# A change to a kernel

A Trainium2 kernel in raw Bass. Each change is traced through the code before it is run; then its result is given, and at the end why.

## The inputs

From the reference program:

~~~python
D_MODEL = 2048
BATCH = 1
SEQ = 256
DEPTH = 2
GRID_W = 64
CTX_LEN = 256
HEAD_DIM = 128
A_Q_HEADS = 8
A_KV_HEADS = 2
B_Q_HEADS = 8
B_KV_HEADS = 2
WINDOW = 128
ATTN_BLOCK = 128
ROPE_THETA = 10000.0
AXIS_DIM = HEAD_DIM // 2
Q_WIDTH = (A_Q_HEADS + B_Q_HEADS) * HEAD_DIM
KV_WIDTH = (A_KV_HEADS + B_KV_HEADS) * HEAD_DIM
ATTN_IN_WIDTH = Q_WIDTH + 2 * KV_WIDTH
HYENA_ORDER = 2
HYENA_IN_WIDTH = (HYENA_ORDER + 1) * D_MODEL
SHORT_CONV = 3
FILTER_EMB = 33
FILTER_HIDDEN = 64
DECAY_TARGET = 1e-2
FAST_DECAY_PCT = 0.3
SLOW_DECAY_PCT = 1.5
MAX_DECAY = math.log(DECAY_TARGET) / FAST_DECAY_PCT
MIN_DECAY = math.log(DECAY_TARGET) / SLOW_DECAY_PCT
D_FF = 4 * D_MODEL
N_MOD = 6
N_ATTN_LAYERS = (DEPTH + 1) // 2
N_HYENA_LAYERS = DEPTH // 2
EPS = 1e-6
kernel_name = 'hybrid_swa_axial_hyena_dit_block'
_drawn_inputs = setup_inputs
def setup_inputs(seed: int = 0) -> dict:
    key = jax.random.key(seed)
    ks = iter(jax.random.split(key, 40))
    def nrm(shape, scale):
        return scale * jax.random.normal(next(ks), shape, jnp.float32)
    D = D_MODEL
    NA = N_ATTN_LAYERS
    NH = N_HYENA_LAYERS
    return {
        'x': nrm((BATCH, SEQ, D), 1.0),
        'c': nrm((BATCH, D), 1.0),
        'ctx': nrm((BATCH, CTX_LEN, D), 1.0),
        'c_ctx': nrm((D,), 1.0),
        'mod_w': nrm((DEPTH, D, N_MOD * D), 0.5 * D ** -0.5),
        'mod_b': nrm((DEPTH, N_MOD * D), 0.01),
        'norm_mix_g': 1.0 + nrm((DEPTH, D), 0.02),
        'norm_mlp_g': 1.0 + nrm((DEPTH, D), 0.02),
        'attn_w_in': nrm((NA, D, ATTN_IN_WIDTH), D ** -0.5),
        'attn_w_out': nrm((NA, Q_WIDTH, D), Q_WIDTH ** -0.5),
        'attn_sink': nrm((NA, A_Q_HEADS), 1.0),
        'attn_q_norm': 1.0 + nrm((NA, HEAD_DIM), 0.02),
        'attn_k_norm': 1.0 + nrm((NA, HEAD_DIM), 0.02),
        'hy_w_in': nrm((NH, D, HYENA_IN_WIDTH), D ** -0.5),
        'hy_b_in': nrm((NH, HYENA_IN_WIDTH), 0.01),
        'hy_conv_w': nrm((NH, SHORT_CONV, HYENA_IN_WIDTH), SHORT_CONV ** -0.5),
        'hy_conv_b': nrm((NH, HYENA_IN_WIDTH), 0.01),
        'hy_f_w1': nrm((NH, FILTER_EMB, FILTER_HIDDEN), FILTER_EMB ** -0.5),
        'hy_f_b1': nrm((NH, FILTER_HIDDEN), 0.1),
        'hy_f_freq1': 1.0 + nrm((NH, FILTER_HIDDEN), 0.02),
        'hy_f_w2': nrm((NH, FILTER_HIDDEN, FILTER_HIDDEN), FILTER_HIDDEN ** -0.5),
        'hy_f_b2': nrm((NH, FILTER_HIDDEN), 0.1),
        'hy_f_freq2': 1.0 + nrm((NH, FILTER_HIDDEN), 0.02),
        'hy_f_w3': nrm((NH, FILTER_HIDDEN, HYENA_ORDER * D), FILTER_HIDDEN ** -0.5),
        'hy_skip': nrm((NH, HYENA_ORDER, D), 0.5),
        'hy_w_out': nrm((NH, D, D), D ** -0.5),
        'hy_b_out': nrm((NH, D), 0.01),
        'mlp_w1': nrm((DEPTH, D, D_FF), D ** -0.5),
        'mlp_w2': nrm((DEPTH, D_FF, D), D_FF ** -0.5),
        'final_g': 1.0 + nrm((D,), 0.02),
    }
def setup_inputs(seed=0):
    import zlib
    import numpy as np
    out = dict(_drawn_inputs(seed))
    spreads = {}
    factors = {'norm_mix_g': 2.884,
     'norm_mlp_g': 4.523,
     'attn_sink': 64.0,
     'attn_q_norm': 8.0,
     'attn_k_norm': 8.0,
     'hy_b_in': 12.164,
     'hy_conv_b': 12.977,
     'hy_f_freq1': 4.704,
     'hy_f_freq2': 5.087,
     'hy_b_out': 200.0,
     'final_g': 24.79}
    for name, (base, spread) in spreads.items():
        noise = np.random.default_rng([zlib.crc32(name.encode()), seed]).standard_normal(out[name].shape)
        drawn = base * np.exp(spread * noise) if base else spread * noise
        out[name] = jnp.asarray(drawn.astype(out[name].dtype))
    for name, factor in factors.items():
        out[name] = (out[name] * factor).astype(out[name].dtype)
    return out
~~~

## The kernel

This version passes the check below. Parts that the changes do not touch are left out, as marked.

~~~python
import math
from contextlib import ExitStack
import numpy as np
import concourse.bass as bass
from concourse import mybir
P = 128
D = 2048
TOK = 256
KB = D // P
D_FF = 4 * D
GRID_W = 64
HEAD = 128
THETA = 10000.0
WINDOW = 128
EPS = 1e-6
# ... lines 16 to 21 left out
HID = 64
# ... lines 23 to 25 left out
NFREQ = 256
N_MOD = 6
UNIT_KB = 4
UNIT_COLS = 256
SLAB = 1024
# ... lines 31 to 36 stand in the diff
F32R = mybir.dt.float32r
ACT = mybir.ActivationFunctionType
ALU = mybir.AluOpType
AX = mybir.AxisListType
ds = bass.ds
VECS = {}
_at = 0
for _name, _n in (("c", KB), ("c_ctx", KB), ("mod_b", 2 * N_MOD * KB), ("mix_g", 2 * KB), ("mlp_g", 2 * KB),
# ... lines 45 to 49 left out
IDENT, SWAP, N_CONST = 0, P, 2 * P
COS, SIN, MASK, N_ROPE = 0, TOK, 2 * TOK, 2 * TOK + 2 * P
NO_SINK = -1e30
def constants():
    f32 = np.float32
    ident = np.eye(P, dtype=f32)
# ... lines 56 to 68 left out
    const = np.concatenate([ident, swap], 1)
# ... lines 70 to 84 left out
    deltas = np.abs(np.linspace(MIN_DECAY, MAX_DECAY, D))
    decay = np.exp(-offs[:, None] * deltas[None])[mirrored].reshape(2, P, 4, 512).transpose(2, 1, 0, 3)
    return {k: np.ascontiguousarray(v, dtype=f32) for k, v in
            (("const", const), ("rope", rope), ("fwd", fwd), ("back", back), ("feats", feats), ("decay", decay))}
def build(nc, a):
    stack = ExitStack()
    def sem(name):
        return stack.enter_context(nc.semaphore(name))
    def sb(name, shape, dt=F32, scope=None):
        return (scope or stack).enter_context(nc.sbuf_tensor(name, shape, dt))
    with stack:
# ... lines 96 to 98 left out
        mod = sb("mod", [P, 2 * N_MOD * KB])
        mod_ctx = sb("mod_ctx", [P, 2 * KB])
        silu = sb("silu", [P, 2 * KB])
        gain = sb("gain", [P, 2 * KB])
        gate_bias = sb("gate_bias", [P, KB])
        ones = sb("ones", [P, 1])
        mod_part = sb("mod_part", [P, 2, SLAB // P])
# ... lines 106 to 110 left out
        tok_sum, tok_rs = sb("tok_sum", [P, 4]), sb("tok_rs", [P, 4])
        tap_sums = sb("tap_sums", [P, 2 * KB])
# ... lines 113 to 118 left out
        acc = sb("acc", [P, 2, SLAB])
# ... lines 120 to 124 left out
        plain_taps = sum_sb[:].rearrange("p a b t -> p a (b t)")
        with ExitStack() as early:
            s = early
            hid_a, hid_k, hid_1 = (sb(n, [HID, TOK], scope=s) for n in ("hid_a", "hid_k", "hid_1"))
            hid_2 = sb("hid_2", [HID, TOK], scope=s)
            f_w = sb("f_w", [HID, 2 * HID + 4], scope=s)
            feats = sb("feats", [FILTER_EMB, TOK], scope=s)
            w3 = sb("w3", [HID, 2, 2, 512], scope=s)
            decay = sb("decay", [P, 2, 2, 512], scope=s)
            taps = sb("taps", [P, 2, 2, 512], scope=s)
            start_part = sb("start_part", [P, 2, 4 * SLAB // P], scope=s)
            spec = sb("spec", [P, 4, 512], scope=s)
            acc_odd = sb("acc_odd", [P, 2, SLAB], scope=s)
            rows = sb("rows", [2, SLAB], scope=s)
            sum_sq = sb("sum_sq", [P, 4, 2 * TOK], scope=s)
            fwd0 = sb("fwd0", [P, 2 * NFREQ], scope=s)
        lat = sb("lat", [P, KB, 2 * TOK], F32R)
        alt = sb("alt", [P, KB, 2 * TOK], F32R)
        with ExitStack() as s:
            hm = sb("hm", [P, 2, 4, TOK], scope=s)
            sq = sb("sq", [P, 2, 4, TOK], scope=s)
            xc = sb("xc", [P, KB, TOK], scope=s)
# ... lines 147 to 161 left out
        ps = stack.enter_context(nc.psum_tensor("ps", [P, 8, 512], F32))
        ps_all = ps[:].rearrange("p b n -> p (b n)")
        spec_dram = nc.dram_tensor("spec_dram", (8, P, 4, 512), F32, kind="Internal").ap()
        ident = const[:, IDENT:IDENT + P]
# ... lines 166 to 168 left out
        def vec(name, i=0, n=1):
            return vecs[:, ds(VECS[name] + i, n)]
        in_const, in_vecs, in_x, in_ctx = sem("in_const"), sem("in_vecs"), sem("in_x"), sem("in_ctx")
# ... lines 172 to 174 left out
        in_w3 = [sem("in_w3_0"), sem("in_w3_1")]
        in_decay = [sem("in_decay_0"), sem("in_decay_1")]
# ... lines 177 to 179 left out
        units_done = sem("units_done")
        lo_copied, psum_free = sem("lo_copied"), sem("psum_free")
        slabs_used, acc_ready = sem("slabs_used"), sem("acc_ready")
        start_landed = [sem(f"start_landed{j}") for j in range(START_RING)]
        start_free = [sem(f"start_free{j}") for j in range(START_RING)]
# ... lines 185 to 191 stand in the diff
        gains, normed, norm_hi, norm_ready = sem("gains"), sem("normed"), sem("norm_hi"), sem("norm_ready")
        spread, modulated, scaled = sem("spread"), sem("modulated"), sem("scaled")
        x_hi_added = sem("x_hi_added")
        squared, hidden_hi, hidden_ready = sem("squared"), sem("hidden_hi"), sem("hidden_ready")
        centred, tapped = sem("centred"), sem("tapped")
        hid_mm, hid_v, hid_sin = sem("hid_mm"), sem("hid_v"), sem("hid_sin")
        taps_mm, taps_plain, taps_ready = sem("taps_mm"), sem("taps_plain"), sem("taps_ready")
        spec_mm, spec_copied, spec_stored = sem("spec_mm"), sem("spec_copied"), sem("spec_stored")
# ... lines 200 to 228 left out
        half = SLAB // P
# ... lines 230 to 244 left out
        def sp_iter(e, T, w, row, col, i, sl, filters={}, k=None):
            for n in range(8):
                e.wait_ge(split_ready, 8 * T + n - 3)
                src = w[ds(row + (n % 4) * UNIT_KB * P, UNIT_KB * P), ds(col + (n // 4) * UNIT_COLS, UNIT_COLS)]
# ... lines 249 to 255 left out
        def sp_filter(e, s_):
            e.wait_ge(spec_v, 12 * s_ + 6)
            e.dma_start(h_spec[:], spec_dram[ds(s_, 1)].rearrange("a p f c -> (a p) f c")).then_inc(h_landed, 16)
        def value_unit(buf, n):
            return buf[:, n % RING].rearrange("p (k a) n -> p k (a n)", k=2)
        def sp_values(e, T, w, col, sl):
            for n in range(8):
                e.wait_ge(split_ready, 8 * T + n - 3)
                src = w[2 * n * P:2 * (n + 1) * P, col:col + 4 * HEAD]
# ... lines 265 to 268 left out
        def start_slot(j):
            j %= START_RING
            return slab[:, j] if j < RING else raw[:, j - RING].rearrange("p k n -> p (k n)")
# ... lines 272 to 336 left out
        def pe_close(e, sl_count, fin, bank, halves=(0, 1)):
# ... lines 338 to 371 left out
                ins = e.tensor_tensor(mod[:, ds(at, half)], mod_part[:, h], vec("mod_b", at, half), ALU.add)
# ... lines 373 to 377 left out
                ins = e.tensor_tensor(mod[:, ds(at, half)], ps[:, bank, h * half:(h + 1) * half], vec("mod_b", at, half),
                                      ALU.add)
# ... lines 380 to 507 left out
        def act_iter(e, T, prev, cur, ctx={}, stats=None, after_unit=None, start=0):
# ... lines 509 to 616 left out
        def dve_enter(e, T, prev, k, r, norm, before=None, behind=None, finish=None):
# ... lines 618 to 641 left out
        def dve_rsqrt(e, r, sums, n, scale, eps, out, *waits, temps=(rs_a, rs_r, rs_y, rs_t)):
            for w in waits:
                e.wait_ge(*w)
            A, R, Y, Tm = (t[:, 0:n] for t in temps)
            e.tensor_scalar(A, sums, scale, eps, ALU.mult, ALU.add).then_inc(rs_v, 1)
            e.wait_ge(rs_v, 6 * r + 1)
            e.reciprocal(R, A).then_inc(rs_v, 1)
            e.wait_ge(rs_root, r + 1)
            e.tensor_tensor(Tm, Y, Y, ALU.mult).then_inc(rs_v, 1)
            e.wait_ge(rs_v, 6 * r + 3)
            e.tensor_tensor(Tm, Tm, A, ALU.mult).then_inc(rs_v, 1)
            e.wait_ge(rs_v, 6 * r + 4)
            e.tensor_scalar(Tm, Tm, -0.5, 1.5, ALU.mult, ALU.add).then_inc(rs_v, 1)
            e.wait_ge(rs_v, 6 * r + 5)
            e.tensor_tensor(out, Y, Tm, ALU.mult).then_inc(rs_v, 1)
            e.wait_ge(rs_v, 6 * r + 6)
        def act_root(e, r, n, temps=(rs_a, rs_r, rs_y, rs_t)):
            e.wait_ge(rs_v, 6 * r + 2)
            e.activation(temps[2][:, 0:n], temps[1][:, 0:n], ACT.Sqrt).then_inc(rs_root, 1)
# ... lines 661 to 665 left out
        def dve_normalise(e, k, src, gains_ap, shift_ap, dst, c):
            if c == 0:
                e.wait_ge(spread, max(k, 1))
            if k == 1:
                e.wait_ge(norm_ready, 4 + c)
            elif c >= 2:
                e.wait_ge(norm_ready, 4 * k + c - 1)
            e.tensor_tensor(norm_part(k, c), src[:, ds(4 * c, 4), :], factors(k),
                            ALU.mult).then_inc(normed, 1)
        def dve_norm_lo(e, k, src, gains_ap, shift_ap, dst, c):
            e.wait_ge(norm_hi, 4 * k + c + 1)
            e.tensor_tensor(dst[:, ds(4 * c, 4), TOK:2 * TOK], norm_part(k, c),
                            dst[:, ds(4 * c, 4), 0:TOK].bitcast(F32), ALU.subtract).then_inc(norm_ready, 1)
        def act_norm_hi(e, k, src, gains_ap, shift_ap, dst, c):
# ... lines 680 to 683 left out
            for kk in range(4):
                kb = ds(4 * c + kk, 1)
                ins = e.activation(h[:, kk], h[:, kk], ACT.Identity, bias=shift_ap[:, kb], scale=gains_ap[:, kb])
            ins.then_inc(modulated, 1)
            e.wait_ge(modulated, 4 * k + c + 1)
            e.activation(dst[:, ds(4 * c, 4), 0:TOK], h, ACT.Copy).then_inc(norm_hi, 1)
        def dve_gain(e, n, dst, scale_cols, g):
            e.scalar_tensor_tensor(dst, scale_cols, 1.0, g, ALU.add, ALU.mult).then_inc(gains, 1)
            e.wait_ge(gains, n)
        def mods(layer, s_):
            return mod[:, (layer * N_MOD + s_) * KB:(layer * N_MOD + s_ + 1) * KB]
        NORM_X = (0, x, gain[:, 0:KB], mods(0, 0), lat)
# ... lines 696 to 735 left out
        HB = SLAB // P
# ... lines 737 to 740 left out
        w_ff = D_FF // D
        block = stack.enter_context(nc.Block())
        @block.sync
        def _(e):
            e.dma_start(vecs[:], a["vecs"]).then_inc(in_vecs, 16)
            e.dma_start(f_w[:, :], a["f_w"]).then_inc(in_fw, 16)
            e.dma_start(feats[:], a["feats"]).then_inc(in_feats, 16)
# ... lines 748 to 769 stand in the diff
            sp_iter(e, T_K, a["attn_w_in"], 0, KV_COL, 0, SL_KV)
            e.wait_ge(norm_ready, 8)
            e.dma_start(rope[:], a["rope"]).then_inc(in_rope, 16)
            sp_values(e, T_V, a["attn_w_in"], KV_COL + KV_HEADS * HEAD, SL_KV)
            def swap_pair(p):
# ... lines 775 to 785 left out
            def woven_unit(m):
# ... lines 787 to 790 left out
                src = w[j * UNIT_KB * P:(j + 1) * UNIT_KB * P, col + g * UNIT_COLS:col + (g + 1) * UNIT_COLS]
                e.dma_start(raw[:, n % RING], src.rearrange("(k p) n -> p k n", p=P)
# ... lines 793 to 816 left out
            with e.Fori(2, 4) as i:
                sp_iter(e, T_OUT + i, a["attn_w_out"], 0, i * 512, i, SL_OUT)
            def mlp(layer, T, q_, sl_up, sl_down):
                sp_call(e, T, 4, a[f"mlp_w1_{layer}"], 0, q_ * D, sl_up)
                sp_call(e, T + 4, 4, a[f"mlp_w2_{layer}"], q_ * D, 0, sl_down)
            mlp(0, T_MLP0, 0, SL_UP0, sl_mlp0(0, 1))
            with e.Fori(1, w_ff) as q_:
                mlp(0, T_MLP0 + 8 * q_, q_, sl_mlp0(q_, 0), sl_mlp0(q_, 1))
            e.wait_ge(spec_stored, 9 * 16)
            for c in range(4):
                for k, part in enumerate((2, 0, 1)):
                    sp_iter(e, T_HY + 3 * c + k, a["hy_w_in"], 0, (c + part * 4) * 512, k, sl_hy(c) if k < 2 else None,
                            {(0, 4): 2 * c - 1, (1, 1): 0 if c == 0 else None, (2, 1): 2 * c if c else None}, k)
            for n in range(8):
                g, j = HOUT_ORDER[n]
                e.wait_ge(split_ready, 8 * T_HOUT + n - 3)
                src = a["hy_w_out"][j * UNIT_KB * P:(j + 1) * UNIT_KB * P, g * UNIT_COLS:(g + 1) * UNIT_COLS]
                e.dma_start(raw[:, n % RING], src.rearrange("(k p) n -> p k n", p=P)
# ... lines 835 to 838 left out
            with e.Fori(1, 4) as i:
                sp_iter(e, T_HOUT + i, a["hy_w_out"], 0, i * 512, i, SL_HOUT)
            mlp(1, T_MLP1, 0, SL_UP1, None)
            with e.Fori(1, w_ff) as q_:
                mlp(1, T_MLP1 + 8 * q_, q_, None, None)
            for c in range(4):
                e.wait_ge(normed, 4 * 5 + c + 1)
                e.dma_start(a["y"][:, 4 * c:4 * c + 4, :], (hm, sq)[c // 2][:, c % 2]).then_inc(stored[c], 16)
# ... lines 847 to 849 left out
        def _(e):
            e.sem_inc(units_done, 8)
            e.sem_inc(taps_mm, 4)
            e.sem_inc(mod_cols, 1)
# ... lines 854 to 860 left out
            e.wait_ge(silu_v, 3)
            e.wait_ge(in_fwd0, 16)
            e.wait_ge(in_const, 16)
            def pe_slab(c, r):
                j = PE_SLABS[r]
                e.wait_ge(start_landed[j % START_RING], 16 * (2 * c + j // START_RING + 1))
                pair = silu[:].rearrange("p (w k) -> p w k", w=2)[:, :, j]
                for b in range(2):
# ... lines 869 to 922 stand in the diff
            def under_values(n):
                if n == 1:
                    e.wait_ge(psum_free, 2 * (T_K + 1))
                if n in (1, 2):
                    pr = n - 1
                    e.wait_ge(b_scaled, 1 + pr)
                    for h in range(2):
                        mm = e.matmul(ps[:, 6 + pr, h * TOK:(h + 1) * TOK], swap,
                                      kt[:, 2 * pr + h, 0:TOK], start=True, stop=True)
                    mm.then_inc(k_swapped, 1)
                if n == 2:
                    for h in range(2):
                        for c in range(4):
                            e.wait_ge(k_squared, h + 1)
                            tb = h * 4 + c
                            mm = e.matmul(ps[:, 2, tb:tb + 1], k_sq[:, 2 * h + c // 2, (c % 2) * P:(c % 2 + 1) * P],
                                          ones[:, 0:1], start=True, stop=True)
                    mm.then_inc(kq_sums, 1)
                if n == 6:
                    e.wait_ge(rs_v, 6 * 2 + 6)
                    e.wait_ge(k_v, 4)
                    for h in range(2):
                        for c in range(4):
                            mm = e.matmul(ps[:, 6 + h, c * P:(c + 1) * P],
                                          rs_k[:, 4 * h + c:4 * h + c + 1].to_broadcast([P, P]),
                                          ident, start=True, stop=True)
                    mm.then_inc(k_spread, 1)
            pe_values(e, T_V, under_values)
            pe_close(e, M_ATT, FIN_KV, 3)
            def woven_unit(m):
                T, n = T_Q + m // 8, m % 8
                g, j = unit_of(T, n)
                if m == 4:
                    e.wait_ge(mod_ready, FIN_KV + 2)
# ... lines 957 to 962 left out
            def pe_step(s_):
# ... lines 964 to 973 left out
                if 3 <= s_ < 35:
# ... lines 975 to 979 left out
                    for kc in range(4):
                        mm = e.transpose(ps[:, 6, kc * P:(kc + 1) * P], probs[s_ % 3][:, kc * P:(kc + 1) * P], ident)
                    mm.then_inc(probs_turned, 1)
                p = pair_at(s_, 2)
                if p is not None and p >= 4:
                    e.wait_ge(q_squared, p - 3)
                    for h in range(2):
                        for tb in range(2):
                            at = 2 * h + tb
                            mm = e.matmul(ps[:, 2 * (p % 2), at:at + 1], lo_sum[:, p % 2, h, tb * P:(tb + 1) * P],
                                          ones[:, 0:1], start=True, stop=True)
                    mm.then_inc(kq_sums, 1)
# ... lines 992 to 1035 left out
            def turn(c, o, hf):
                e.wait_ge(folded[hf], 2 * c + o + 1)
                for tb in range(2):
                    for fb in range(2):
                        mm = e.transpose(ps[:, 5 + 2 * hf, tb * 256 + fb * P:tb * 256 + (fb + 1) * P],
                                         z_tok[:, hf, tb, fb * P:(fb + 1) * P], ident)
                mm.then_inc(turned, 1)
            def spectrum(c, o, hf):
                if c == 0 and o == 0:
                    e.wait_ge(in_fwd, 16)
                    e.wait_ge(mod_ready, FIN_HY + 1)
# ... lines 1047 to 1049 left out
                for f in range(4):
                    mm = e.matmul(ps[:, 4 + 2 * hf + f // 2, (f % 2) * 256:(f % 2 + 1) * 256],
                                  fwd[:, f * P:(f + 1) * P], z_tok[:, hf, SIDE[f], :], start=True, stop=True)
                mm.then_inc(z_spec, 1)
            def invert(c, o, hf):
# ... lines 1055 to 1057 left out
                for fb in range(2):
                    for f in range(4):
                        mm = e.matmul(ps[:, 4 + 2 * hf, fb * TOK:(fb + 1) * TOK],
                                      y_spec[:, hf, f, fb * P:(fb + 1) * P], back[:, f, :],
                                      start=(f == 0), stop=(f == 3))
                mm.then_inc(y_back, 1)
# ... lines 1064 to 1085 left out
            with e.Fori(1, 4) as i:
# ... lines 1087 to 1089 left out
            with e.Fori(1, w_ff - 1) as q_:
# ... lines 1091 to 1093 left out
        def _(e):
            e.sem_inc(hi_ready, 8)
            e.sem_inc(lo_copied, 2)
            e.sem_inc(spec_copied, 2)
            e.wait_ge(in_vecs, 16)
            e.activation(silu_e[:], vec("c", 0, 2 * KB), ACT.Exp, scale=-1.0).then_inc(silu_exp, 1)
            e.wait_ge(hid_v, 7)
# ... lines 1101 to 1107 stand in the diff
                        e.wait_ge(spec_mm, 4 * (2 * c + o) + f + 1)
                        e.activation(spec[:, f], ps[:, 2 + f % 2, :], ACT.Copy).then_inc(spec_copied, 1)
                        if f == 0:
# ... lines 1111 to 1127 stand in the diff
            for c in range(4):
                act_norm_hi(e, *NORM_X, c)
                if c < 2:
                    act_split(e, T_Q0, c + 2)
            act_iter(e, T_Q0, None, Queries(0), {5: 0, 7: 1}, start=4)
            act_root(e, 1, 32)
            act_iter(e, T_K, Queries(0), Keys(), {0: 2, 1: 3})
            def under_values(n):
                if n == 4:
                    e.wait_ge(psum_free, 2 * (T_K + 1))
                    for h in range(2):
                        e.activation(k_sq[:, 2 * h:2 * h + 2, :].rearrange("p a t -> p (a t)"), kt[:, 2 + h, :],
                                     ACT.Square).then_inc(k_squared, 1)
                if n == 6:
                    act_root(e, 2, 8)
            act_iter(e, T_V, Keys(), Values(), after_unit=under_values)
            def act_step(s_):
# ... lines 1145 to 1155 left out
                if s_ < 32:
                    e.wait_ge(row_max, s_ + 1)
                    m = sm[:, s_ % 2]
                    e.activation(probs[s_ % 3][:], ps[:, 4 + s_ % 2, :], ACT.Exp, bias=m[:, 0:1],
                                 scale=rs_q[:, s_:s_ + 1], accum_out=m[:, 1:2])
                    e.activation(m[:, 2:3], vec("sink", s_ // 2), ACT.Exp, bias=m[:, 0:1]).then_inc(exp_done, 1)
# ... lines 1162 to 1166 left out
                if p is not None and p >= 4:
                    e.wait_ge(psum_free, pair_done(p))
                    e.wait_ge(kq_sums, p - 3)
                    e.activation(lo_sum[:, p % 2], q_pair(p), ACT.Square).then_inc(q_squared, 1)
                p = pair_at(s_, 2)
                if p is not None and p >= 4:
                    act_root(e, p - 1, 4)
# ... lines 1174 to 1190 left out
            def mlps(layer, k):
                mlp(layer, 0, None)
                def before(q_):
# ... lines 1194 to 1261 left out
            def scale_last(c):
                e.wait_ge(squares, squares_before(5) + (5 if c == 3 else c + 1))
                for f in range(4 * c, 4 * c + 4):
                    xf = x[:, f]
                    ins = e.activation(xf, xf, ACT.Identity, scale=vec("final_g", f))
                ins.then_inc(scaled, 1)
# ... lines 1268 to 1273 left out
            act_root(e, 10, 2)
            scale_last(3)
        @block.vector
        def _(e):
            e.sem_inc(split_ready, 8)
            e.sem_inc(psum_free, 2)
            e.sem_inc(slabs_used, 4)
            for j in range(START_RING):
                e.sem_inc(start_free[j], 1)
            e.sem_inc(mod_ready, 1)
            e.sem_inc(taps_ready, 4)
            e.sem_inc(sq_summed, 2)
            e.sem_inc(start_summed, 1)
            e.sem_inc(spec_stored, 16)
            e.sem_inc(head_ready, 2)
            e.sem_inc(spec_v, 6)
            for hf in range(2):
                e.sem_inc(conv_v[hf], 1)
            e.memset(ones[:], 1.0).then_inc(started, 1)
            e.wait_ge(silu_exp, 1)
            e.tensor_scalar(silu_e[:], silu_e[:], 1.0, None, ALU.add).then_inc(silu_v, 1)
            e.wait_ge(silu_v, 1)
            e.reciprocal(silu[:], silu_e[:]).then_inc(silu_v, 1)
            e.wait_ge(silu_v, 2)
            e.tensor_tensor(silu[:], silu[:], vec("c", 0, 2 * KB), ALU.mult).then_inc(silu_v, 1)
            def hidden_arg(n, b, fr):
                e.wait_ge(hid_mm, n + 1)
                e.tensor_scalar(hid_a[:], ps[0:HID, n, 0:TOK], b, fr, ALU.add, ALU.mult).then_inc(hid_v, 1)
                e.wait_ge(hid_v, 7 * n + 1)
                e.tensor_scalar(hid_k[:], hid_a[:], 1.0 / (2.0 * math.pi), MAGIC, ALU.mult, ALU.add).then_inc(hid_v, 1)
                e.wait_ge(hid_v, 7 * n + 2)
                e.tensor_scalar(hid_k[:], hid_k[:], MAGIC, None, ALU.subtract).then_inc(hid_v, 1)
                parts = [6.28125, 0.0019340515136718750]
                parts.append(2.0 * math.pi - sum(parts))
                for m, part in enumerate(parts):
                    e.wait_ge(hid_v, 7 * n + 3 + m)
                    e.scalar_tensor_tensor(hid_a[:], hid_k[:], -part, hid_a[:], ALU.mult, ALU.add).then_inc(hid_v, 1)
                e.wait_ge(hid_v, 7 * n + 6)
                e.tensor_scalar(hid_a[:], hid_a[:], 3.1415925, -3.1415925, ALU.min, ALU.max).then_inc(hid_v, 1)
            e.wait_ge(in_fw, 16)
# ... lines 1314 to 1376 stand in the diff
            dve_iter(e, T_Q0, None, Queries(0), 0, None, None, {5: 0, 7: 1}, start=4)
            dve_rsqrt(e, 1, tap_sums[:], 32, 0.5, EPS, rs_filter[:], (rows_copied, 4))
            dve_iter(e, T_K, Queries(0), Keys(), 0, SL_KV, None, {0: 2, 1: 3})
            qn, kn = vec("q_norm"), vec("k_norm")
            sin_b = sin.rearrange("p (a t) -> p a t", a=1).to_broadcast([P, 2, TOK])
            cos_b = cos.rearrange("p (a t) -> p a t", a=1).to_broadcast([P, 2, TOK])
            def rotate_keys(dst, bank, n):
                e.tensor_tensor(k_sin, ps[:, bank, :].rearrange("p (a t) -> p a t", a=2), sin_b, ALU.mult)
                e.tensor_tensor(dst, dst, cos_b, ALU.mult).then_inc(k_v, 1)
                e.wait_ge(k_v, n + 1)
                e.tensor_tensor(dst, dst, k_sin, ALU.add).then_inc(k_v, 1)
                e.wait_ge(k_v, n + 2)
            def under_values(n):
                if n == 4:
                    e.tensor_scalar(neg_sink[:], vec("sink", 0, HEADS), -1.0, None, ALU.mult)
# ... lines 1392 to 1398 left out
                if n == 6:
                    dve_rsqrt(e, 2, ps[:, 2, 0:8], 8, 1.0 / HEAD, EPS, rs_k[:], (kq_sums, 1))
# ... lines 1401 to 1403 left out
            def rotate_pair(p):
# ... lines 1405 to 1409 left out
                e.tensor_tensor(q_pair(p), q_pair(p), turned_q, ALU.add).then_inc(q_v, 1)
                e.wait_ge(q_v, 3 * p + 3)
            def dve_step(s_):
                if s_ >= 6 and s_ % 2 == 0:
                    head = (s_ - 6) // 2
                    e.wait_ge(head_hi, head + 1)
                    e.tensor_tensor(alt[:, head, TOK:2 * TOK], ps[:, 7, 0:TOK],
                                    alt[:, head, 0:TOK].bitcast(F32), ALU.subtract).then_inc(head_ready, 1)
                if s_ < 32:
# ... lines 1419 to 1422 left out
                    if s_ < 16:
                        part = scores_s[:, (1 - s_ % 2) * P:(2 - s_ % 2) * P]
                        e.tensor_tensor(part, part, mask[:, s_ % 2, :], ALU.add).then_inc(scored_v, 1)
                        e.wait_ge(scored_v, scored(s_) + 1)
                    e.tensor_reduce(m[:, 3:4], scores_s, AX.X, ALU.max, negate=True).then_inc(scored_v, 1)
# ... lines 1428 to 1430 left out
                if 1 <= s_ < 33:
                    m = sm[:, (s_ - 1) % 2]
                    e.wait_ge(exp_done, s_)
                    e.tensor_tensor(m[:, 1:2], m[:, 1:2], m[:, 2:3], ALU.add).then_inc(scored_w, 1)
# ... lines 1435 to 1662 left out
~~~

## The check

Each version is built for the chip and then run in the instruction-level simulator with its race detector on. The run must end, and the outputs must be finite and agree with the reference within bounds. A version can fail by a data race, a semaphore race, a deadlock, NaN or inf, wrong values, a read of memory that it has not written, or a refusal by the build. The simulator fills memory that was never written with NaN and refuses most reads of bytes that still belong to an earlier tile. The race detector takes semaphore waits and drains, with what follows from them, as order. Queue order serves between TensorE's matmuls and transposes, except in the row-tile case below; on another engine it does not order a compute instruction's write after an earlier compute instruction's read, whatever the distance. It also counts as data races, when nothing orders them, two engines on one PSUM bank and 32-partition quadrant, reads included; two matmuls from different row tiles of one tiling mode into one bank and quadrant; and two Pool instructions in which different Q7 cores both read or both write the same 16 partitions, the cores being counted from each operand's start partition. A wait on an engine's compute instruction covers its earlier compute instructions. Most reads of SBUF or PSUM bytes last written under another tensor's name are refused, padding included.

## Change 1, to the kernel above

~~~diff
--- before.py
+++ after.py
@@ -31,6 +31,7 @@
 RING = 4
 PE_SLABS = (1, 3, 5, 7, 9, 11, 13, 14)
 SIDE = (0, 1, 1, 0)
+X_LOADS = {(0, 4): 0, (0, 7): 1, (0, 10): 2, (1, 4): 3, (1, 7): 4, (1, 10): 5, (2, 4): 6, (2, 7): 7}
 START_RING = 8
 MAGIC = 1.5 * 2.0 ** 23
 F32 = mybir.dt.float32
@@ -185,7 +186,8 @@
         rows_copied, start_turned, start_summed = sem("rows_copied"), sem("start_turned"), sem("start_summed")
         sq_summed, stat_summed, sq_added = sem("sq_summed"), sem("stat_summed"), sem("sq_added")
         mod_cols, mod_ready, mod_summed = sem("mod_cols"), sem("mod_ready"), sem("mod_summed")
-        started = sem("started")
+        started, sq_half, start_reduced = sem("started"), sem("sq_half"), sem("start_reduced")
+        start_done = sem("start_done")
         silu_exp, silu_v = sem("silu_exp"), sem("silu_v")
         squares, square_sums = sem("squares"), sem("square_sums")
         rs_v, rs_root = sem("rs_v"), sem("rs_root")
@@ -748,22 +750,21 @@
             e.dma_start(const[:], a["const"]).then_inc(in_const, 16)
             e.dma_start(fwd0[:], a["fwd"]).then_inc(in_fwd0, 16)
             e.wait_ge(started, 1)
-            with e.Fori(0, 2) as cc:
-                for par in range(2):
-                    c = 2 * cc + par
-                    for j in range(16):
-                        e.wait_ge(start_free[j % START_RING], 2 * c + j // START_RING + 1)
-                        e.dma_start(start_slot(j), a["mod_w"][0, j * P:(j + 1) * P, ds(c * SLAB, SLAB)]
-                                    ).then_inc(start_landed[j % START_RING], 16)
-                        if j == 1:
-                            e.wait_ge(taps_mm, 2 * c + 2)
-                            e.dma_start(w3[:, par], a["w3"][:, :, ds(512 * c, 512)]).then_inc(in_w3[par], 16)
-                            e.wait_ge(taps_ready, 2 * c + 2)
-                            e.dma_start(decay[:, par], a["decay"][ds(c, 1)].rearrange("a p t n -> (a p) t n")
-                                        ).then_inc(in_decay[par], 16)
-                        if j in (4, 7):
-                            name, dst, signal = (("x", x, in_x), ("ctx", xc, in_ctx))[j // 7]
-                            e.dma_start(dst[:, ds(4 * c, 4), :], a[name][:, ds(4 * c, 4), :]).then_inc(signal, 16)
+            for c in range(4):
+                for j in range(16):
+                    e.wait_ge(start_free[j % START_RING], 2 * c + j // START_RING + 1)
+                    e.dma_start(start_slot(j), a["mod_w"][0, j * P:(j + 1) * P, c * SLAB:(c + 1) * SLAB]
+                                ).then_inc(start_landed[j % START_RING], 16)
+                    if j == 1:
+                        e.wait_ge(taps_mm, 2 * c + 2)
+                        e.dma_start(w3[:, c % 2], a["w3"][:, :, 512 * c:512 * (c + 1)]).then_inc(in_w3[c % 2], 16)
+                        e.wait_ge(taps_ready, 2 * c + 2)
+                        e.dma_start(decay[:, c % 2], a["decay"][c]).then_inc(in_decay[c % 2], 16)
+                    if (c, j) in X_LOADS:
+                        m = X_LOADS[c, j]
+                        name, dst, signal = (("x", x, in_x), ("ctx", xc, in_ctx))[m % 2]
+                        part = slice(m // 2 * 4, m // 2 * 4 + 4)
+                        e.dma_start(dst[:, part, :], a[name][:, part, :]).then_inc(signal, 16)
             for j in range(START_RING):
                 e.wait_ge(start_free[j], 4 * 2 + 1)
             sp_iter(e, T_Q0, a["attn_w_in"], 0, 0, 0, None)
@@ -869,54 +870,70 @@
                     mm = e.matmul(ps[0:2, 4 + b, :], pair, start_slot(j)[:, b * 512:(b + 1) * 512],
                                   start=(r == 0), stop=(r == len(PE_SLABS) - 1))
                 mm.then_inc(start_free[j % START_RING], 1)
-            with e.Fori(0, 2) as cc:
-                for par in range(2):
-                    c = 2 * cc + par
-                    for o in range(2):
-                        if o == 0:
-                            e.wait_ge(start_summed, c + 1)
-                        pe_slab(c, 4 * o)
-                        if o == 0:
-                            e.wait_ge(in_w3[par], 16 * (cc + 1))
-                        e.wait_ge(taps_ready, 2 * c + o + 4)
-                        for tb in range(2):
-                            mm = e.matmul(ps[:, tb, :], hid_2[:, tb * P:(tb + 1) * P], w3[:, par, o, :],
-                                          start=True, stop=True)
-                        mm.then_inc(taps_mm, 1)
-                        pe_slab(c, 4 * o + 1)
-                        if o == 1:
-                            pe_slab(c, 6)
-                            pe_slab(c, 7)
-                        e.wait_ge(taps_ready, 2 * c + o + 5)
-                        e.wait_ge(spec_copied, 4 * (2 * c + o) + 2)
-                        for b in range(4):
-                            for tb in range(2):
-                                e.transpose(ps[:, 6 + b // 2, (b % 2) * TOK + tb * P:(b % 2) * TOK + (tb + 1) * P],
-                                            taps[:, o, tb, b * P:(b + 1) * P], ident)
-                        for f in range(4):
-                            e.wait_ge(spec_copied, 4 * (2 * c + o) + f + 1)
-                            e.matmul(ps[:, 2 + f % 2, :], fwd0[:, f * P:(f + 1) * P], taps[:, o, SIDE[f], :],
-                                     start=True, stop=True).then_inc(spec_mm, 1)
-                        if o == 0:
-                            pe_slab(c, 2)
-                            pe_slab(c, 3)
+            def pe_filter(c, o):
+                e.wait_ge(taps_ready, 2 * c + o + 5)
+                e.wait_ge(spec_copied, 4 * (2 * c + o) + 2)
+                if o == 0:
+                    e.wait_ge(start_summed, 2 * c + 1)
+                for b in range(4):
+                    for tb in range(2):
+                        e.transpose(ps[:, 6 + b // 2, (b % 2) * TOK + tb * P:(b % 2) * TOK + (tb + 1) * P],
+                                    taps[:, o, tb, b * P:(b + 1) * P], ident)
+                if c == 3 and o == 0:
+                    e.wait_ge(stat_summed, 1)
+                for f in range(4):
+                    e.wait_ge(spec_copied, 4 * (2 * c + o) + f + 1)
+                    e.matmul(ps[:, 2 + f % 2, :], fwd0[:, f * P:(f + 1) * P], taps[:, o, SIDE[f], :],
+                             start=True, stop=True).then_inc(spec_mm, 1)
+            def pe_start_close(c, w, bank):
+                e.wait_ge(start_free[15 % START_RING], 2 * c + 3)
+                if w == 0:
                     e.wait_ge(rows_copied, c + 1)
-                    e.wait_ge(start_free[15 % START_RING], 2 * c + 3)
-                    for w in range(2):
-                        for b in range(half):
-                            e.transpose(ps[:, 4 + 2 * w + b // 4, (b % 4) * P:(b % 4 + 1) * P],
-                                        (acc, acc_odd)[par][:, w, b * P:(b + 1) * P], ident)
+                    e.wait_ge(spec_copied, 4 * (2 * c + 2) + 2)
                     for b in range(half):
-                        mm = e.transpose(ps[:, 0, 2 * b:2 * b + 2], rows[:, b * P:(b + 1) * P], ident[0:2, 0:2])
-                    mm.then_inc(start_turned, 1)
-            e.wait_ge(sq_summed, 10)
+                        e.transpose(ps[:, 2, 2 * b:2 * b + 2], rows[:, b * P:(b + 1) * P], ident[0:2, 0:2])
+                else:
+                    e.wait_ge(start_reduced, 2 * c + 1)
+                for b in range(half):
+                    mm = e.transpose(ps[:, bank + b // 4, (b % 4) * P:(b % 4 + 1) * P],
+                                     (acc, acc_odd)[c % 2][:, w, b * P:(b + 1) * P], ident)
+                mm.then_inc(start_turned, 1)
             for c in range(4):
-                for b in range(4):
-                    mm = e.matmul(ps[:, 1, 4 * c + b:4 * c + b + 1], sum_sq[:, c, b * P:(b + 1) * P], ones[:, 0:1],
-                                  start=True, stop=True)
-            mm.then_inc(square_sums, 8)
-            e.wait_ge(start_summed, 5)
+                if c:
+                    e.wait_ge(rows_copied, c)
+                pe_slab(c, 0)
+                if c:
+                    pe_start_close(c - 1, 0, 6)
+                for o in range(2):
+                    if o == 1:
+                        pe_slab(c, 4)
+                    e.wait_ge(in_w3[c % 2], 16 * (c // 2 + 1))
+                    e.wait_ge(taps_ready, 2 * c + o + 4)
+                    for tb in range(2):
+                        mm = e.matmul(ps[:, tb, :], hid_2[:, tb * P:(tb + 1) * P], w3[:, c % 2, o, :],
+                                      start=True, stop=True)
+                    mm.then_inc(taps_mm, 1)
+                    pe_slab(c, 4 * o + 1)
+                    if o == 0:
+                        if c:
+                            pe_start_close(c - 1, 1, 6)
+                        pe_slab(c, 2)
+                    if c == 3 and o == 0:
+                        e.wait_ge(sq_summed, 10)
+                        for i in range(4):
+                            for b in range(4):
+                                mm = e.matmul(ps[:, 3, 4 * i + b:4 * i + b + 1], sum_sq[:, i, b * P:(b + 1) * P],
+                                              ones[:, 0:1], start=True, stop=True)
+                        mm.then_inc(square_sums, 8)
+                    pe_filter(c, o)
+                    if o == 0:
+                        pe_slab(c, 3)
+                pe_slab(c, 6)
+                pe_slab(c, 7)
+            e.wait_ge(spec_copied, 4 * 8 + 2)
             pe_spread(e, 0, 4)
+            pe_start_close(3, 0, 4)
+            pe_start_close(3, 1, 0)
             pe_iter(e, T_Q0, lat, lambda j: (norm_ready, 1 + j))
             e.wait_ge(mod_ready, 2)
             pe_iter(e, T_K, lat, lambda j: (norm_ready, 5 + j), alt)
@@ -1101,7 +1118,12 @@
             e.activation(hid_1[:], hid_a[:], ACT.Sin).then_inc(hid_sin, 1)
             e.wait_ge(hid_v, 14)
             e.activation(hid_2[:], hid_a[:], ACT.Sin).then_inc(hid_sin, 1)
-            with e.Fori(0, 4) as c:
+            def square_inputs(m):
+                e.wait_ge(sq_summed, m + 1)
+                src, landed = ((x, in_x), (xc, in_ctx))[m % 2]
+                e.wait_ge(landed, 16 * (m // 2 + 1))
+                e.activation(sq[:, m % 2], src[:, m // 2 * 4:m // 2 * 4 + 4, :], ACT.Square).then_inc(squares, 1)
+            for c in range(4):
                 for o in range(2):
                     e.wait_ge(spec_stored, 16 * (2 * c + o + 1))
                     for f in range(4):
@@ -1111,17 +1133,17 @@
                             for b in range(4):
                                 turned_taps = ps[:, 6 + b // 2, (b % 2) * TOK:(b % 2 + 1) * TOK]
                                 e.activation(turned_taps, turned_taps, ACT.Square,
-                                             accum_out=tap_sums[:, ds(o * KB + 4 * c + b, 1)])
+                                             accum_out=tap_sums[:, o * KB + 4 * c + b:o * KB + 4 * c + b + 1])
                     e.wait_ge(spec_copied, 4 * (2 * c + o) + 4 + 2)
-                    e.dma_start(spec_dram[ds(2 * c + o, 1)].rearrange("a p f c -> (a p) f c"), spec[:]
-                                ).then_inc(spec_stored, 16)
-                    if o == 0:
-                        e.wait_ge(sq_summed, 2 * c + 2)
-                        for k, (src, landed) in enumerate(((x, in_x), (xc, in_ctx))):
-                            e.wait_ge(landed, 16 * (c + 1))
-                            e.activation(sq[:, k], src[:, ds(4 * c, 4), :], ACT.Square).then_inc(squares, 1)
+                    e.dma_start(spec_dram[2 * c + o], spec[:]).then_inc(spec_stored, 16)
+                    if o == 0 and c < 3:
+                        square_inputs(3 * c)
+                    if o == 0 and c == 3:
+                        act_root(e, 0, 4)
+                e.wait_ge(start_free[PE_SLABS[-1] % START_RING], 2 * c + 3)
                 e.activation(rows[:].rearrange("w (b n) -> w b n", b=2), ps[0:2, 4:6, :], ACT.Copy).then_inc(rows_copied, 1)
-            act_root(e, 0, 4)
+                for m in range(3 * c + 1, min(3 * c + 3, 8)):
+                    square_inputs(m)
             e.wait_ge(spec_stored, 9 * 16)
             act_split(e, T_Q0, 0)
             act_split(e, T_Q0, 1)
@@ -1314,63 +1336,76 @@
             b1, fr1, b2, fr2 = (f_w[:, 2 * HID + n:2 * HID + n + 1] for n in range(4))
             hidden_arg(0, b1, fr1)
             hidden_arg(1, b2, fr2)
-            with e.Fori(0, 2) as cc:
-                for par in range(2):
-                    c = 2 * cc + par
-                    sums = (acc, acc_odd)[par]
-                    mine = [j for j in range(16) if j not in PE_SLABS]
-                    for r, j in enumerate(mine):
-                        if r in (1, 5):
-                            o = r // 5
-                            e.wait_ge(taps_mm, 2 * c + o + 5)
-                            e.wait_ge(in_decay[par], 16 * (cc + 1))
-                            e.tensor_tensor(plain_taps, ps[:, 0:2, :], decay[:, par], ALU.mult).then_inc(taps_plain, 1)
-                            e.wait_ge(taps_plain, 2 * c + o + 1)
-                            e.tensor_tensor(taps[:, o, 0], plain_taps[:, 0], plain_taps[:, 1], ALU.add)
-                            e.tensor_tensor(taps[:, o, 1], plain_taps[:, 0], plain_taps[:, 1],
-                                            ALU.subtract).then_inc(taps_ready, 1)
-                        e.wait_ge(start_landed[j % START_RING], 16 * (2 * c + j // START_RING + 1))
-                        s_ = start_slot(j)
-                        if r == 0:
-                            e.tensor_scalar(sums[:, 0], s_, silu[:, 0:1], None, ALU.mult).then_inc(acc_ready, 1)
-                            e.tensor_scalar(sums[:, 1], s_, silu[:, KB:KB + 1], None,
-                                            ALU.mult).then_inc(start_free[j % START_RING], 1)
-                        else:
-                            before = mine[r - 1]
-                            e.wait_ge(acc_ready, len(mine) * c + r)
-                            e.scalar_tensor_tensor(sums[:, 0], s_, silu[:, j:j + 1], sums[:, 0],
-                                                   ALU.mult, ALU.add).then_inc(acc_ready, 1)
-                            e.wait_ge(start_free[before % START_RING], 2 * c + before // START_RING + 2)
-                            e.scalar_tensor_tensor(sums[:, 1], s_, silu[:, KB + j:KB + j + 1], sums[:, 1],
-                                                   ALU.mult, ALU.add).then_inc(start_free[j % START_RING], 1)
-                    for k in range(2):
-                        e.wait_ge(squares, 2 * c + k + 1)
-                        e.tensor_reduce(sum_sq[:, ds(c, 1), k * TOK:(k + 1) * TOK].rearrange("p a t -> p (a t)"),
-                                        sq[:, k].rearrange("p k t -> p t k"), AX.X, ALU.add).then_inc(sq_summed, 1)
-                    e.wait_ge(start_turned, c + 1)
-                    for w in range(2):
-                        ins = e.tensor_reduce(mod_part[:, w], ps[:, 4 + 2 * w:6 + 2 * w, :].rearrange(
-                            "p a (b k) -> p (a b) k", k=P), AX.X, ALU.add)
-                    ins.then_inc(silu_v, 1)
-                    e.wait_ge(silu_v, 4 + c)
-                    e.tensor_tensor(start_part[:, :, ds(half * c, half)], mod_part[:],
-                                    ps[:, 0, 0:2 * half].rearrange("p (b w) -> p w b", w=2), ALU.add).then_inc(start_summed, 1)
-            e.wait_ge(start_summed, 5)
-            for w, dst in enumerate((mod, mod_ctx)):
-                ins = e.tensor_tensor(dst[:, 0:2 * KB], start_part[:, w], vec("mod_b", 0, 2 * KB), ALU.add)
-            ins.then_inc(mod_ready, 1)
+            def start_taps(c, o):
+                e.wait_ge(taps_mm, 2 * c + o + 5)
+                e.wait_ge(in_decay[c % 2], 16 * (c // 2 + 1))
+                e.tensor_tensor(plain_taps, ps[:, 0:2, :], decay[:, c % 2], ALU.mult).then_inc(taps_plain, 1)
+                e.wait_ge(taps_plain, 2 * c + o + 1)
+                e.tensor_tensor(taps[:, o, 0], plain_taps[:, 0], plain_taps[:, 1], ALU.add)
+                e.tensor_tensor(taps[:, o, 1], plain_taps[:, 0], plain_taps[:, 1],
+                                ALU.subtract).then_inc(taps_ready, 1)
+            def sum_squares(m):
+                b = sq[:, m % 2]
+                e.wait_ge(squares, m + 1)
+                e.tensor_tensor(b[:, 0:2], b[:, 0:2], b[:, 2:4], ALU.add).then_inc(sq_half, 1)
+                e.wait_ge(sq_half, m + 1)
+                e.tensor_tensor(sum_sq[:, m // 2, m % 2 * TOK:(m % 2 + 1) * TOK], b[:, 0], b[:, 1],
+                                ALU.add).then_inc(sq_summed, 1)
+            def start_close(c, w, bank):
+                e.wait_ge(start_turned, 2 * c + w + 1)
+                e.tensor_reduce(mod_part[:, w], ps[:, bank:bank + 2, :].rearrange("p a (b k) -> p (a b) k", k=P),
+                                AX.X, ALU.add).then_inc(start_reduced, 1)
+                e.wait_ge(start_reduced, 2 * c + w + 1)
+                e.tensor_tensor(start_part[:, w, half * c:half * (c + 1)], mod_part[:, w],
+                                ps[:, 2, 0:2 * half].rearrange("p (b w) -> p w b", w=2)[:, w], ALU.add
+                                ).then_inc(start_summed, 1)
+            mine = [j for j in range(16) if j not in PE_SLABS]
+            for c in range(4):
+                sums = (acc, acc_odd)[c % 2]
+                for r, j in enumerate(mine):
+                    if c and r == 1:
+                        start_close(c - 1, 0, 6)
+                    if r in (2, 6):
+                        start_taps(c, r // 6)
+                    if c and r == 3:
+                        start_close(c - 1, 1, 6)
+                        for m in range(3 * c - 2, min(3 * c, 8)):
+                            sum_squares(m)
+                    if c < 3 and r == 5:
+                        sum_squares(3 * c)
+                    if c == 3 and r == 5:
+                        e.wait_ge(square_sums, 8)
+                        e.tensor_reduce(tok_sum[:], ps[:, 3, 0:16].rearrange("p (c b) -> p b c", b=4), AX.X,
+                                        ALU.add).then_inc(stat_summed, 1)
+                    e.wait_ge(start_landed[j % START_RING], 16 * (2 * c + j // START_RING + 1))
+                    s_ = start_slot(j)
+                    if r == 0:
+                        e.tensor_scalar(sums[:, 0], s_, silu[:, 0:1], None, ALU.mult).then_inc(acc_ready, 1)
+                        e.tensor_scalar(sums[:, 1], s_, silu[:, KB:KB + 1], None,
+                                        ALU.mult).then_inc(start_free[j % START_RING], 1)
+                    else:
+                        before = mine[r - 1]
+                        e.wait_ge(acc_ready, len(mine) * c + r)
+                        e.scalar_tensor_tensor(sums[:, 0], s_, silu[:, j:j + 1], sums[:, 0],
+                                               ALU.mult, ALU.add).then_inc(acc_ready, 1)
+                        e.wait_ge(start_free[before % START_RING], 2 * c + before // START_RING + 2)
+                        e.scalar_tensor_tensor(sums[:, 1], s_, silu[:, KB + j:KB + j + 1], sums[:, 1],
+                                               ALU.mult, ALU.add).then_inc(start_free[j % START_RING], 1)
+                    if c == 3 and r == 6:
+                        e.wait_ge(stat_summed, 1)
+                        dve_rsqrt(e, 0, tok_sum[:], 4, 1.0 / D, EPS, tok_rs[:])
+            dve_normalise(e, *NORM_X, 0)
+            dve_normalise(e, *NORM_X, 1)
+            for w, dst, bank in ((0, mod, 4), (1, mod_ctx, 0)):
+                start_close(3, w, bank)
+                e.wait_ge(start_summed, 8 + w)
+                e.tensor_tensor(dst[:, 0:2 * KB], start_part[:, w], vec("mod_b", 0, 2 * KB), ALU.add).then_inc(start_done, 1)
+                e.wait_ge(start_done, w + 1)
+                dve_gain(e, w + 1, gain[:, w * KB:(w + 1) * KB], (mods(0, 1), mod_ctx[:, KB:2 * KB])[w], vec("mix_g", 0, KB))
+            e.sem_inc(mod_ready, 1)
             e.sem_inc(mod_summed, 1)
-            e.wait_ge(square_sums, 8)
-            e.tensor_reduce(tok_sum[:], ps[:, 1, 0:16].rearrange("p (c b) -> p b c", b=4), AX.X,
-                            ALU.add).then_inc(stat_summed, 1)
-            e.wait_ge(stat_summed, 1)
-            dve_rsqrt(e, 0, tok_sum[:], 4, 1.0 / D, EPS, tok_rs[:])
-            e.wait_ge(mod_ready, 2)
-            dve_gain(e, 1, gain[:, 0:KB], mods(0, 1), vec("mix_g", 0, KB))
-            dve_gain(e, 2, gain[:, KB:2 * KB], mod_ctx[:, KB:2 * KB], vec("mix_g", 0, KB))
-            dve_normalise(e, *NORM_X, 0)
             for c in range(4):
-                if c < 3:
+                if 1 <= c < 3:
                     dve_normalise(e, *NORM_X, c + 1)
                 dve_split(e, T_Q0, c)
                 dve_norm_lo(e, *NORM_X, c)
~~~

### Trace

1. The hunks, in order.
 - Constants: `X_LOADS` maps eight (c, j) pairs to m = 0..7.
 - Semaphores: new `sq_half`, `start_reduced`, `start_done`.
 - SP: the start loop is unrolled; x and ctx loads follow `X_LOADS`.
 - PE: `pe_filter` and `pe_start_close` are new. Closes of c = 0..2 go to banks 6-7, rows to bank 2, square sums to bank 3, the last close to banks 4-5 and 0-1.
 - ACT: `square_inputs`, a `start_free[6]` wait before the rows copy, `act_root(e, 0, 4)` inside c = 3.
 - DVE: `start_taps`, `sum_squares`, `start_close`; the rsqrt is moved into c = 3, and two normalise chunks are moved ahead of the last close and the gains.

2. SP counts. `start_free` starts at 1 and gets two increments per c, so the final wait for 9 is 1 + 8. In c = 2 the `w3` load waits `taps_mm` 6 = 4 + 2, which is tap matmul (0,1), the last reader of parity 0. `decay` waits `taps_ready` 6, also (0,1). The slices `a["decay"][c]` and `w3[:, c % 2]` match in shape. The loads cover m = 0..7, each x and ctx quarter once, 64 per semaphore.

3. Can the `in_x` wait for 16 be met by another load? m = 0 goes at (0,4) and m = 2 at (0,10), with no wait on the first between them. The Trainium skill, "DMA: Bandwidth & Descriptors", warns that two DMAs in flight on one semaphore can meet an intermediate wait early. The old loop issued x of c + 1 at (c+1,4), after `start_free[4]` from DVE j = 12, which also does not follow ACT's wait. The loads are now closer in time. It stays a residual risk.

4. PE slab order per c: r = 0, 1, 2, 3, 4, 5, 6, 7, with start at 0 and stop at 7. Banks 4-5 stay open through the iteration; the closes of c - 1 use 6-7 and 2, and the tap matmuls use 0-1. Slab (c,0) waits `rows_copied` c. ACT copies rows after `start_free[6]` >= 2c+3: j = 6 brings it to 2c+2, and j = 14, landing only after that slot was freed, brings it to 2c+3. That increment is PE's own for r = 7, so it covers the whole accumulation, and also the earlier transposes of the previous `rows`.

5. `pe_start_close(c, 0, 6)` waits `start_free[7]` 2c+3, which is DVE j = 15, covering both sums. It waits `spec_copied` 8c+10 = 2 + 4(2c+2), all copies of c. ACT's Squares on banks 6-7 sit between the f = 0 and f = 1 copies, so they are covered. w = 1 waits `start_reduced` 2c+1, so DVE has left banks 6-7.

6. Is bank 2 overwritten while DVE still reads rows for w = 1? The next spectrum matmul into it is `pe_filter(c+1, 0)`, waiting `start_summed` 2(c+1)+1. Starting at 1 with two increments per c, that is 3 for c + 1 = 1: both additions of c = 0 are done. The filter's transposes into 6-7 stand after the same wait.

7. `start_close` counts: `start_turned` 2c+w+1, first 1, last 8; `start_reduced` likewise. `mod_part[:, w]` is rewritten after being read one c earlier: the PE close behind `start_turned` waited DVE's j = 15, later than that read. `acc` is rewritten at c = 2, r = 0; DVE had waited `start_turned` 2 in c = 1. The operand `[:, w]` is [P, 8], with `mod_part[:, w]` also [P, 8], one PSUM input.

8. Squares. ACT order: m = 0 | 1, 2 | 3 | 4, 5 | 6 | 7. DVE order: 0 at (0, r5); 1, 2 at (1, r3); 3 at (1, r5); 4, 5 at (2, r3); 6 at (2, r5); 7 at (3, r3). ACT's wait `sq_summed` m+1 is 2 + (m-1), the sum of m-2, which had the same half of `sq`. m = 2 waits 3, given by sum 0. The in-place halves are ordered by `sq_half` m+1. The total reaches 10, as PE expects.

9. Is there a cycle in c = 1? ACT's m = 3 waits `sq_summed` 4, from DVE r = 3, which needs `squares` 2 and 3 from ACT's end of c = 0 and PE's close (0,1). That close needs slab j = 3 and `start_reduced` 1 from DVE r = 1. Nothing there waits for ACT's m = 3.

10. In c = 3, PE writes bank 3 after `sq_summed` 10; `spec_copied` 26 was already waited for, so ACT has left the bank. DVE r = 5 reads 16 columns after `square_sums` 8; the filter waits `stat_summed` 1. ACT then blocks in `act_root` for `rs_v` 2. DVE reaches it after r = 6, needing `taps_mm` 12; PE's tap matmul (3,1) needs `taps_ready` 11 and filter (3,0), whose four copies ACT issued before blocking. Slab j = 12 needs j = 0 to 4 freed, which DVE does at r = 0 to 2 and PE ahead of filter (3,0). There is no cycle.

11. Taps: `start_taps(c, o)` waits PE's matmul (c,o), queued after filter (c-1,o), so `taps` is free. That matmul waited the previous `taps_ready`, ordering the rewrite of `plain_taps`.

12. The tail: `spec_copied` 34 frees banks 2, 3, 6, 7; `pe_spread`'s bank is in left-out lines. Close (3,0) waits `rows_copied` 4 before banks 4-5. Close (3,1) into banks 0-1 waits `start_reduced` 7, a DVE instruction after the last tap read. `start_summed` 8 and 9 match 1+7 and 1+8. `start_done` orders `mod` before each gain, and `gains` is waited for before the plain `mod_ready` increment.

13. Normalise chunks 0 and 1 now raise `normed` 1 and 2 before `gain` and `mod` exist. They themselves read only x and the spread factors. Does ACT, which reads `gains_ap` and `shift_ap`, wait for more than `normed`? The four head lines of `act_norm_hi` are left out, so this is not decided by the printed code. Chunks 2 and 3 wait `norm_ready` 1 and 2, so the two-deep `norm_part` is respected.

14. Space: the early block is 61,200 bytes, below the 65,536 of `lat` and `alt`, so `hm`, written earlier now, does not lie over `rows` or `acc_odd`. `start_part` lies under `lat`'s last quarter, written only for chunk 3, after DVE's last close.

15. Forecast: every printed count, bank hand-over and blocking chain closes. The riskiest new access is PE's rows transpose into bank 2 amid the spectrum; `e.wait_ge(start_summed, 2 * c + 1)` closes it. The remaining doubt is ACT's read of the gains behind unseen lines, which would be a data race, and then the shared `in_x`. A pass is the likelier result.

Verdict before the run: it passes the check (chance of passing: 66 in 100).

### Result

The version passed the check.

## Why change 1 passed

A near version failed with a data race:

~~~text
PsumBankConflict: PSUM bank conflict (core 0): PE WRITE(ps) and the earlier DVE READ(ps) both use PSUM bank 2, partitions 0-31, and nothing orders them: the earlier instruction is DVE instruction #55 and engine PE is only synchronized with DVE instructions through #54.
Prior Instruction I-14285 : DVE TensorTensor wait:S[start_reduced]>=2 out=[dt.float32@start_part_set+32:[[64, 128], [1, 8]]] in=[dt.float32@mod_part_set+8:[[16, 128], [1, 8]], dt.float32@ps_set+1025:[[4096, 128], [2, 8]]] op=AluOpType.add  update:S[closed_v]++1
[cut]
~~~

From that version to this one:

~~~diff
--- before.py
+++ after.py
@@ -187,5 +187,5 @@
         sq_summed, stat_summed, sq_added = sem("sq_summed"), sem("stat_summed"), sem("sq_added")
         mod_cols, mod_ready, mod_summed = sem("mod_cols"), sem("mod_ready"), sem("mod_summed")
-        started, sq_half, start_reduced, closed_v = sem("started"), sem("sq_half"), sem("start_reduced"), sem("closed_v")
+        started, sq_half, start_reduced = sem("started"), sem("sq_half"), sem("start_reduced")
         start_done = sem("start_done")
         silu_exp, silu_v = sem("silu_exp"), sem("silu_v")
@@ -875,5 +875,5 @@
                 e.wait_ge(spec_copied, 4 * (2 * c + o) + 2)
                 if o == 0:
-                    e.wait_ge(start_summed, c + 1)
+                    e.wait_ge(start_summed, 2 * c + 1)
                 for b in range(4):
                     for tb in range(2):
@@ -1359,7 +1359,5 @@
                 e.tensor_tensor(start_part[:, w, half * c:half * (c + 1)], mod_part[:, w],
                                 ps[:, 2, 0:2 * half].rearrange("p (b w) -> p w b", w=2)[:, w], ALU.add
-                                ).then_inc(closed_v, 1)
-                if w == 1:
-                    e.sem_inc(start_summed, 1)
+                                ).then_inc(start_summed, 1)
             mine = [j for j in range(16) if j not in PE_SLABS]
             for c in range(4):
@@ -1401,5 +1399,5 @@
             for w, dst, bank in ((0, mod, 4), (1, mod_ctx, 0)):
                 start_close(3, w, bank)
-                e.wait_ge(closed_v, 7 + w)
+                e.wait_ge(start_summed, 8 + w)
                 e.tensor_tensor(dst[:, 0:2 * KB], start_part[:, w], vec("mod_b", 0, 2 * KB), ALU.add).then_inc(start_done, 1)
                 e.wait_ge(start_done, w + 1)
~~~

The place most easily broken is PSUM bank 2. `pe_start_close(c, 0, 6)` puts the turned rows there, DVE reads them in two additions, and `pe_filter(c + 1, 0)` then writes spectrum matmuls over them.

`e.wait_ge(start_summed, 2 * c + 1)` keeps this right. The semaphore starts at 1, and each addition carries `.then_inc(start_summed, 1)`, so the filter of c = 1 waits for 3, after both additions of c = 0.

In the near version the additions raised `closed_v`, and a bare `e.sem_inc(start_summed, 1)` followed the second. The filter waited for `c + 1`, which is 2 at c = 1, so the count itself was right. The message names the second addition (`start_reduced` >= 2, `update:S[closed_v]++1`, input `ps_set+1025`) as DVE #55, with PE synchronized only through #54. The prior instruction is printed. The PE writer's line is cut, so it is likely the first bank 2 matmul of that filter.

The deciding rule is in the Trainium skill, PSUM page: an increment run by the sequencer waits for dispatch of earlier instructions, not for their completion, so it must sit on the producing instruction or a later compute instruction of that engine, or come with a wait or an explicit drain. The message agrees. The plain `e.sem_inc(mod_ready, 1)` still present follows `e.wait_ge(gains, n)` inside `dve_gain`, so it announces finished work.

The trace in hindsight. Step 6 decided it: two attached increments per iteration take `start_summed` from 1 to 3 before bank 2 is rewritten. It counts the increments without remarking that they sit on the additions themselves, which is all that separates this version from the near one. Step 12 left the bank of `pe_spread` to unprinted lines, and step 13 left ACT's wait before the gains there; the pass shows that the simulator found no race at either. The `in_x` doubt of step 3 raised nothing in the simulator, but its behaviour on a chip is not run and stays open.

To carry over. When a change moves the signal that releases a PSUM bank, check that the increment is attached to the last engine instruction reading the bank or to a later compute instruction of that engine, or follows a wait on it or an explicit drain, as well as that the count matches.
